# A change to a kernel

A Trainium2 kernel in Tile for eight cores. Each change is traced through the code before it is run; then its result is given, and at the end why.

## The inputs

From the reference program:

~~~python
D_MODEL = 1024
BATCH = 1
SEQ = 512
DEPTH = 2
MEM_LEN = 256
D_FF = 2816
D_CONV = 512
CONV_WIDTH = 31
D_SGU = 512
SGU_GROUPS = 4
SGU_CHUNK = 128
SGU_GROUP_DIM = D_SGU // SGU_GROUPS
NSA_HEADS = 8
NSA_KV_GROUPS = 2
NSA_HEADS_PER_GROUP = NSA_HEADS // NSA_KV_GROUPS
NSA_HEAD_DIM = 64
CMP_LEN = 32
CMP_STRIDE = 16
SEL_BLOCK = 64
TOP_N = 16
WINDOW = 512
Q_BLOCK = 128
X_HEADS = 4
X_HEAD_DIM = 128
N_BRANCHES = 3
NEG_INF = -1e30
FORCE_SCORE = 1e4
EPS = 1e-6
COLS_CONV = 2 * D_CONV
COLS_SGU = 2 * D_SGU
COLS_Q = NSA_HEADS * NSA_HEAD_DIM
COLS_KV = 3 * 2 * NSA_KV_GROUPS * NSA_HEAD_DIM
COLS_NSA_GATE = NSA_HEADS * 3
COLS_MERGE = N_BRANCHES * D_MODEL
IN_COLS = COLS_CONV + COLS_SGU + COLS_Q + COLS_KV + COLS_NSA_GATE + COLS_MERGE
SPLITS = [COLS_CONV,
          COLS_CONV + COLS_SGU,
          COLS_CONV + COLS_SGU + COLS_Q,
          COLS_CONV + COLS_SGU + COLS_Q + COLS_KV,
          COLS_CONV + COLS_SGU + COLS_Q + COLS_KV + COLS_NSA_GATE]
~~~

The reference program's inputs, by name, type and shape, before any split over the cores:

~~~text
x: bfloat16 [1, 512, 1024]
mem: bfloat16 [1, 256, 1024]
norm_ffn1: bfloat16 [2, 1024]
ffn1_wi: bfloat16 [2, 1024, 5632]
ffn1_wo: bfloat16 [2, 2816, 1024]
norm_mix: bfloat16 [2, 1024]
w_in: bfloat16 [2, 1024, 6424]
conv_w: bfloat16 [2, 31, 512]
conv_b: bfloat16 [2, 512]
conv_ln_g: bfloat16 [2, 512]
conv_ln_b: bfloat16 [2, 512]
conv_out: bfloat16 [2, 512, 1024]
sgu_norm: bfloat16 [2, 512]
sgu_ws: bfloat16 [2, 4, 128, 128]
sgu_b: bfloat16 [2, 4, 128]
sgu_out: bfloat16 [2, 512, 1024]
nsa_q_norm: bfloat16 [2, 64]
nsa_k_norm: bfloat16 [2, 3, 64]
cmp_pe: bfloat16 [2, 2, 32, 64]
cmp_w1: bfloat16 [2, 2, 2048, 64]
cmp_w2: bfloat16 [2, 2, 64, 64]
nsa_out: bfloat16 [2, 512, 1024]
w_out: bfloat16 [2, 1024, 1024]
norm_xattn: bfloat16 [2, 1024]
mem_norm: bfloat16 [2, 1024]
xq: bfloat16 [2, 1024, 512]
xkv: bfloat16 [2, 1024, 1024]
xq_norm: bfloat16 [2, 128]
xk_norm: bfloat16 [2, 128]
xo: bfloat16 [2, 512, 1024]
norm_ffn2: bfloat16 [2, 1024]
ffn2_wi: bfloat16 [2, 1024, 5632]
ffn2_wo: bfloat16 [2, 2816, 1024]
~~~

## The kernel

This version passes the check below. Parts that the changes do not touch are left out, as marked.

~~~python
import ml_dtypes
import numpy as np
import concourse.bass as bass
from concourse import mybir
from concourse.kernels.custom_comms.mesh import (
    tile_mesh_allgather_device,
    tile_mesh_alltoall_device,
)
A = mybir.ActivationFunctionType
OP = mybir.AluOpType
AX = mybir.AxisListType
BF = mybir.dt.bfloat16
# ... lines 13 to 18 stand in the diff
TH = 256
TS = 32
EPS = 1e-6
# ... lines 22 to 35 left out
def _tables():
# ... lines 37 to 45 left out
    id2 = np.concatenate([np.eye(64), np.eye(64)], 0).astype(np.float32)
# ... lines 47 to 51 left out
        rows[h, 0] = sl * 256 * (pos // 256)
        rows[h, 1] = sl * (pos % 256)
    return tab, rows
# ... lines 55 to 61 stand in the diff
    pid = nc.sync.partition_id()
    pools = {}
    import contextlib
    with contextlib.ExitStack() as st:
        def sb(name, bufs=1):
            return st.enter_context(tc.sbuf_pool(name=name, bufs=bufs))
        cp = sb("const")
        wp = sb("weights")
        stp = sb("state")
        ap = sb("act", 1)
        xp = sb("xchg", 1)
        sm = sb("small", 2)
        rq = sb("rsqrt", 1)
        ps_mm = st.enter_context(tc.psum_pool(name="ps_mm", bufs=3))
        ps_s = st.enter_context(tc.psum_pool(name="ps_s", bufs=1))
# ... lines 77 to 83 stand in the diff
            return ps_x.tile([128, 512], F32, name=name, tag="sm")
        def small16(name, dt=HF):
            return ps_x.tile([128, 1024], dt, name=name, tag="sm")
        def rsq(out, x, eps, scale=1.0):
            P, n = out.shape[0], out.shape[1]
# ... lines 89 to 99 stand in the diff
        dma(out=tab[:], in_=tab_d[:, :])
        ident, dmask, triu = tab[:, 0:128], tab[:, 128:256], tab[:, 256:384]
        cmask, id2, validb = tab[:, 384:512], tab[:, 512:576], tab[:, 576:580]
# ... lines 103 to 119 left out
        gT = [{} for _ in range(L)]
        for l in range(L):
            for key, rws, width in (("a", G1R, 128), ("b", G2R, 64)):
# ... lines 123 to 132 left out
                pt = small16(f"gps{key}{l}", BF)
# ... lines 134 to 148 left out
            wi = wp.tile([128, 8, 704], BF, name=f"wi{which}_{l}", tag="wi", bufs=2)
            wo = wp.tile([128, 3, 1024], BF, name=f"wo{which}_{l}", tag="wo", bufs=2)
# ... lines 151 to 160 left out
        def load_mid(l):
            w = {}
            win = ins["w_in"]
            wch = wp.tile([128, 8, 704], BF, name=f"wch{l}", tag="wch")
            wtk = wp.tile([128, 8, 387], BF, name=f"wtk{l}", tag="wtk")
            def cols(dst, o, off, n):
                dma(out=dst[:, :, o:o + n], in_=win[l, :, bass.ds(off, n)].rearrange("(k p) n -> p k n", p=128))
            kv = 2560
            grp = (pid // 4) * 64
            cols(wtk, 0, pid * 64 + 2048, 64)
            cols(wtk, 64, grp + kv + 2 * 128, 64)
            cols(wtk, 128, grp + kv + 4 * 128, 64)
            cols(wtk, 192, pid * 3 + 3328, 3)
            cols(wtk, 195, grp + kv + 3 * 128, 64)
# ... lines 175 to 190 stand in the diff
            dma(out=pe[:], in_=ins["cmp_pe"][l].rearrange("i l d -> (i l) d"))
            cwr = wp.tile([16, 128], BF, name=f"cwr{l}", tag="cwr")
            V.memset(cwr[:], 0.0)
            dma(out=cwr[0:15, :].rearrange("i (e c) -> i e c", e=2), in_=ins["conv_w"][l, 0:30, :].rearrange("(i e) c -> i e c", e=2))
            dma(out=cwr[15:16, 0:64], in_=ins["conv_w"][l, 30:31, :])
            wsr = wp.tile([128, 128], BF, name=f"wsr{l}", tag="wsr")
            dma(out=wsr[:], in_=ins["sgu_ws"][l, bass.ds(pid // 2, 1)].rearrange("a t s -> (a t) s"))
            sbr = wp.tile([1, 128], BF, name=f"sbr{l}", tag="sbr")
# ... lines 199 to 207 stand in the diff
                t_ = w3[:, i] if i < 3 else xo[:]
                for kk in range(0, 4, 2):
                    dma(out=t_[:, kk:kk + 2, :], in_=ins[nm][l, kk * 128:(kk + 2) * 128, :].rearrange("(k p) n -> p k n", p=128))
                w[nm] = t_
            wout = wp.tile([128, 8, 1024], BF, name=f"wout{l}", tag="wout")
            for kk in range(0, 8, 2):
                dma(out=wout[:, kk:kk + 2, :], in_=ins["w_out"][l, kk * 128:(kk + 2) * 128, :].rearrange("(k p) n -> p k n", p=128))
            w["w_out"] = wout
            xq = wp.tile([128, 8, 512], BF, name=f"xq{l}", tag="xq")
            for kk in range(0, 8, 4):
                dma(out=xq[:, kk:kk + 4, :], in_=ins["xq"][l, kk * 128:(kk + 4) * 128, :].rearrange("(k p) n -> p k n", p=128))
            w["xq"] = xq
        def prep_mid(l, w):
            pt = small16(f"cwps{l}", BF)
            PE.transpose(pt[:, 0:16], w["cwr"][:, :], ident[:16, :16])
            cwT = wp.tile([128, 16], F32, name=f"cwT{l}", tag="cwT")
# ... lines 224 to 230 stand in the diff
            wsT = wp.tile([128, 128], BF, name=f"wsT{l}", tag="wsT")
            V.tensor_tensor(wsT[:], pt[:, 0:128], triu, op=OP.mult)
# ... lines 233 to 244 stand in the diff
        qT = stp.tile([66, T], HF, name="qT")
        kT = [stp.tile([66, T], HF, name=f"kT{i}") for i in range(2)]
        kcT = stp.tile([66, 32], HF, name="kcT")
        V.memset(qT[64:66, :], 1.0)
        qA = stp.tile([128, T], HF, name="qA")
        kA = [stp.tile([128, T], HF, name=f"kA{i}") for i in range(2)]
        kcA = stp.tile([128, 32], HF, name="kcA")
        for i in range(2):
            dma(out=kT[i][64:66, :], in_=rows_d[bass.ds(pid, 1), :, 0:512].rearrange("a r n -> (a r) n"))
# ... lines 254 to 260 stand in the diff
        wffn[0, 1] = load_ffn(0, 1)
        for h in range(2):
            pt = small16(f"xps{h}", BF)
            for ct in range(8):
# ... lines 265 to 273 stand in the diff
                mm(p[:, 0:TS], ones_d[:], sq[:, ct, :], ct == 0, ct == 7)
            rs = sm.tile([128, TS], F32, name="rs", tag="rs")
            rsq(rs[:], p[:, 0:TS], EPS)
            def view(t_):
                return t_[:].rearrange("p (t c) -> p c t", c=8) if tok else t_[:].rearrange("p (c t) -> p c t", c=8)
# ... lines 279 to 282 left out
            V.tensor_tensor(hg[:], hg[:], bc(rs[:], 1, [128, 8, TS]), op=OP.mult)
            S.copy(view(n), hg[:])
            nl = xp.tile([128, 8 * TS], HF, name="nshl", tag=f"nshl{h}")
            V.tensor_tensor(view(nl), hg[:], view(n), op=OP.subtract)
            return n, nl
# ... lines 288 to 307 stand in the diff
                    for k in range(8):
                        for i, n_ in enumerate(na):
# ... lines 310 to 316 stand in the diff
                    V.tensor_tensor(hh[:sz, m, :], u[:sz], p[:sz, TH:2 * TH], op=OP.mult)
                else:
                    V.tensor_tensor(u[:sz], u[:sz], p[:sz, TH:2 * TH], op=OP.mult)
                    S.copy(hh[:sz, m, :], u[:sz])
                    V.tensor_tensor(hs[1][:sz, m, :], u[:sz], hh[:sz, m, :], op=OP.subtract)
            if hl:
                ys, yr = xl[h]
            else:
                ys = xp.tile([128, 8, 8, TS], HF, name="ys", tag=f"ys{h}")[:]
                yr = xp.tile([128, 8, 8 * TS], HF, name="yr", tag=f"yr{h}")[:]
            for cp_ in range(4):
                p = bank("fyp")
                for e in range(2):
                    ct = 2 * cp_ + e
                    for m, (o, sz) in enumerate(MT):
                        for i, h_ in enumerate(hs):
                            mm(p[:, e * TH:(e + 1) * TH], wo[:sz, m, ct * 128:(ct + 1) * 128], h_[:sz, m, :],
                               m == 0 and i == 0, m == 2 and i == len(hs) - 1)
                dst = ys[:, :, 2 * cp_:2 * cp_ + 2, :].rearrange("p s c t -> p c s t")
                srcp = p[:, :].rearrange("p (c s t) -> p c s t", c=2, s=8)
                if cp_ % 2 == 0:
# ... lines 338 to 344 stand in the diff
                    V.tensor_tensor(yr[:, 0:w_], yr[:, 0:w_], yr[:, w_:2 * w_], op=OP.add)
                V.scalar_tensor_tensor(hf, yr[:, 0], 0.25, hf, op0=OP.mult, op1=OP.add)
            else:
                p = small("yrp")
# ... lines 349 to 351 left out
        def mix_gates(h, na, w):
            gs = mixs[h][:, 0]
            for b in range(3):
                p = bank("gp")
                for k in range(8):
# ... lines 357 to 363 stand in the diff
            S.activation(x2[:P, 0:n], x, A.Square)
            inner = ap.tile([128, 256], F32, name="gin", tag="u", bufs=2)
            V.scalar_tensor_tensor(inner[:P, 0:n], x2[:P, 0:n], 1.0 / 0.044715, x, op0=OP.add, op1=OP.mult)
            th = x2
# ... lines 368 to 380 left out
        def mix_in(l, h, na, w):
            r = {}
            t0 = h * TH
# ... lines 384 to 387 left out
            gate = sm.tile([128, 2, 3], F32, name="gate", tag=f"gate{h}")
            vg = ap.tile([128, 2, 64], F32, name="vg", tag=f"vg{h}")
            vss = sm.tile([128, 2], F32, name="vss", tag=f"vss{h}")
            for j in range(2):
                tt = 2 * h + j
# ... lines 393 to 396 left out
                sq = ap.tile([128, 3, 64], F32, name="qsq", tag="qsq")
# ... lines 398 to 406 left out
                if tt == 0:
                    V.tensor_tensor(gate[:, j, 0:1], gate[:, j, 0:1], validb[:, 0:1], op=OP.mult)
                S.copy(vtk[:, tt].rearrange("p a d -> p (a d)"), p[:, 195:323])
                gelu2(vg[:, j, :], p[:, 323:387], 128, 64)
                vsq = ap.tile([128, 64], F32, name="vsq", tag="vsq")
# ... lines 412 to 418 stand in the diff
                pt = small("qkps")
                for j in range(2):
                    PE.transpose(pt[:64, j * 128:(j + 1) * 128], qk[:, j, i, :], id32[:])
                put_qk(dst, dA, cs, pt[:64, 0:256], gain, hl, i == 0)
            pa = bank("pa")
            for e in range(2):
# ... lines 425 to 435 stand in the diff
                    mm(pu[:64, 0:TH], w["ch"][:, k, 256:320], n_[:, :, k], k == 0 and i == 0, k == 7 and i == nn - 1)
            ug = ap.tile([64, TH], F32, name="ug", tag=f"ug{h}")
            gelu2(ug[:], pu[:64, 0:TH], 64, TH)
            r["ug"] = ug
            return r
        def mix_branch(l, h, r, w):
            g = gT[l]
            t0 = h * TH
            bs = mixs[h][0:64, 1]
            hl = l == 0
            nb, b0 = NBLK[h], BLK0[h]
            pc = small("cps")
# ... lines 448 to 454 stand in the diff
            for i in range(2):
                V.tensor_scalar(hid[:, i, 0:nb], pc[:64, i * 32:i * 32 + nb], w["peb"][:, i:i + 1], None, op0=OP.add)
                S.activation(cth[:, i, 0:nb], hid[:, i, 0:nb], A.Tanh, scale=0.5)
                V.scalar_tensor_tensor(hb[:, i, 0:nb], cth[:, i, 0:nb], 1.0, hid[:, i, 0:nb], op0=OP.add, op1=OP.mult)
            pk = small("ckp")
            for i in range(2):
                mm(pk[:nb, i * 64:(i + 1) * 64], hb[:, i, 0:nb], w["cw2"][:, i, :])
            V.tensor_scalar(vc[h][:nb, :], pk[:nb, 64:128], 0.5, None, op0=OP.mult)
# ... lines 463 to 469 left out
            pt = small("kcps")
# ... lines 471 to 473 left out
            for j in range(2):
                tt = 2 * h + j
                ln = (tt + 1) * 128
                q_ = qT[:, tt * 128:(tt + 1) * 128]
                ps = ps_s.tile([128, 2, 512], F32, name="sc", tag="sc")
# ... lines 479 to 485 left out
                if hl:
                    mm(pcs[:, 0:nbt], qA[:, tt * 128:(tt + 1) * 128], kcA[:, 0:nbt], False, False)
                mm(pcs[:, 0:nbt], ident, cmask[:, tt * 32:tt * 32 + nbt], False, True)
                nm = sm.tile([128, 3], F32, name="nm", tag="nm")
# ... lines 490 to 515 stand in the diff
                pTc = ap.tile([16, 2, 128], HF, name="pTcs", tag="pTcs", bufs=2)
                for hh_ in range(h + 1):
                    V.tensor_copy(pTc[:NBLK[hh_], hh_, :], ptc[:NBLK[hh_], hh_ * 128:(hh_ + 1) * 128])
                po = small("po")
                first = True
                for hh_ in range(h + 1):
                    mm(po[:64, 0:128], vc[hh_][:NBLK[hh_], :], pTc[:NBLK[hh_], hh_, :], first, False)
# ... lines 523 to 529 stand in the diff
                mm(pcv[:64, 0:TH], w["cdg"][:, i, :], hp[:, t0 + 2 * i:t0 + 2 * i + TH], i == 0, i == 15)
            V.tensor_scalar(bs[:, :, 0, :], pcv[:64, 0:TH].rearrange("p (s t) -> p s t", s=8), 0.5, g["conv_b"], op0=OP.mult, op1=OP.add)
            vst = sm.tile([128, 2], F32, name="vst", tag="vst")
            V.tensor_reduce(vst[:], r["vsa"][:].rearrange("p r j -> p j r"), axis=AX.X, op=OP.add)
# ... lines 534 to 536 left out
            for j in range(2):
                vn = ap.tile([128, 64], HF, name="vn", tag="vn", bufs=2)
                V.scalar_tensor_tensor(vn[:], r["vg"][:, j, :], vrs[:, j:j + 1], w["sgn"][:], op0=OP.mult, op1=OP.mult)
                mm(pm[:64, j * 128:(j + 1) * 128], vn[:], w["wsT"][:], True, False)
                mm(pm[:64, j * 128:(j + 1) * 128], ones_x[0:1, 0:64], w["sbr"][0:1, :], False, True)
            V.scalar_tensor_tensor(bs[:, :, 1, :], r["ug"][:].rearrange("p (s t) -> p s t", s=8), 0.5,
# ... lines 543 to 549 stand in the diff
            xc = br[:, :, 0, :]
# ... lines 551 to 561 stand in the diff
                mm(p2[:64, 0:TS], ones_c[0:64, 0:64], sq[:, r_, :], r_ == 0, r_ == 7)
            rs = sm.tile([64, TS], F32, name="lrs", tag="lrs")
            rsq(rs[:], p2[:64, 0:TS], EPS, 64.0)
            V.tensor_tensor(xm[:], xm[:], bc(rs[:], 1, [64, 8, TS]), op=OP.mult)
            V.tensor_tensor(xm[:], xm[:], bc(g["conv_ln_g"], 2, [64, 8, TS]), op=OP.mult)
# ... lines 567 to 580 stand in the diff
                    for k in range(4):
                        mm(p[:, ct * TS:(ct + 1) * TS], w[nm][:, k, ct * 128:(ct + 1) * 128], bx[:, b, k, :], k == 0, k == 3)
                V.scalar_tensor_tensor(ms[:, min(b, 1)], gv[:, :, b, :], 1.0, p[:, 0:8 * TS].rearrange("p (c t) -> p c t", c=8),
# ... lines 584 to 590 stand in the diff
                for k in range(8):
                    mm(p[:, ct * TS:(ct + 1) * TS], w["w_out"][:, k, ct * 128:(ct + 1) * 128], mb[:, k, :], k == 0, k == 7)
            hf = hT[h][:].rearrange("p c t -> p (c t)")
            V.scalar_tensor_tensor(hf, p[:, 0:8 * TS], 0.5, hf, op0=OP.mult, op1=OP.add)
        def xattn(l, h, w):
# ... lines 596 to 598 left out
            ns = [n_[:].rearrange("p (c t) -> p c t", c=8) for n_ in norm_shard(h, g["norm_xattn"], hl=hl) if n_ is not None]
            p = bank("xqp")
            for hd in range(4):
                for k in range(8):
# ... lines 603 to 619 stand in the diff
            s_ = small("xs")
            for hd in range(4):
                o_ = s_[hd * 32:(hd + 1) * 32, 0:256]
                c_ = slice(hd * TS, (hd + 1) * TS)
                mm(o_, qx[:, c_], KT[:, hd, :], True, not hl)
                if hl:
                    mm(o_, ql[:, c_], KT[:, hd, :], False, False)
# ... lines 627 to 649 stand in the diff
                for hd in range(4):
                    mm(py[:, ct * TS:(ct + 1) * TS], w["xo"][:, hd, ct * 128:(ct + 1) * 128], oT[:, hd * TS:(hd + 1) * TS], hd == 0, hd == 3)
            hf = hT[h][:].rearrange("p c t -> p (c t)")
            V.tensor_tensor(hf, py[:, 0:8 * TS], hf, op=OP.add)
        mem = [None, None]
# ... lines 655 to 661 stand in the diff
            memr = sc2[:, 0:2048].rearrange("p (m d) -> p m d", m=2)
# ... lines 663 to 676 stand in the diff
            for m in range(2):
                V.tensor_scalar(memn[:, m, :], memr[:, m, :], mrs[:, m:m + 1], None, op0=OP.mult)
            for c4 in range(0, 8, 2):
                pt = small("memps")
                for c in range(2):
                    for m in range(2):
                        PE.transpose(pt[:, c * 256 + m * 128:c * 256 + (m + 1) * 128], memn[:, m, (c4 + c) * 128:(c4 + c + 1) * 128], id32[:])
# ... lines 684 to 706 stand in the diff
                    rs = ap.tile([128, 256], F32, name="kmrs", tag="u", bufs=2)
                    for c in range(2):
                        rsq(rs[:, c * 128:(c + 1) * 128], p2[:, c * 128:(c + 1) * 128], 128 * EPS, 64.0)
                    V.scalar_tensor_tensor(rs[:], src, gT[l]["xqk"][:, 1:2], rs[:], op0=OP.mult, op1=OP.mult)
# ... lines 711 to 713 left out
                for m in range(2):
                    pt = small("vmps")
# ... lines 716 to 719 left out
        lo_t = wp.tile([128, 2, 8, 8 * TS], HF, name="nlo", tag="wi", bufs=2)
        na = [ag_norm(h, gT[0]["norm_ffn1"], lo=lo_t) for h in range(2)]
        xs3 = wp.tile([128, 6, 2048], BF, name="xscr3", tag="w3")
        xs1 = wp.tile([128, 2, 2048], BF, name="xscr1", tag="xo")
# ... lines 724 to 772 stand in the diff
~~~

## The check

Each version is built for the chip and then run in the instruction-level simulator with its race detector on. The run must end, and the outputs must be finite and agree with the reference within bounds. A version can fail by a data race, a semaphore race, a deadlock, NaN or inf, wrong values, a read of memory that it has not written, or a refusal by the build. The simulator fills memory that was never written with NaN and refuses most reads of bytes that still belong to an earlier tile. Tile gives a tile its slot at its first write; tiles of one tag take their slots in the order in which the code first writes them, while other ready work may be reordered; a deadlock over slots is found when the kernel is built.

## Change 1, to the kernel above

~~~diff
--- before.py
+++ after.py
@@ -13,6 +13,10 @@
 HF = mybir.dt.float16
 F32 = mybir.dt.float32
 I32 = mybir.dt.int32
+RS_M = 1.5856994809035072e9
+RS_A = -3.320374383509904
+RS_B = 4.953648754356055
+RS_S = 6.934214796974336
 RG = [list(range(8))]
 L = 2
 T = 512
@@ -55,7 +59,14 @@
 def kernel(tc, ins, outs):
     nc = tc.nc
     V, S, PE, G = nc.vector, nc.scalar, nc.tensor, nc.gpsimd
-    dma = nc.sync.dma_start
+    gate = [None]
+    def dma(out, in_):
+        i_ = nc.sync.dma_start(out=out, in_=in_)
+        if gate[0] is not None:
+            tc.add_manual_dep(i_.ins, gate[0].ins.name,
+                              mybir.DependencyInfo(mybir.DependencyClass.Sync, mybir.DependencyReason.DATA),
+                              reason="weight loads yield to the first exchange")
+        return i_
     tab_np, rows_np = _tables()
     tab_d = nc.inline_tensor(tab_np.astype(ml_dtypes.bfloat16), name="tabs")
     rows_d = nc.inline_tensor(rows_np.astype(np.float16), name="alibi_rows")
@@ -77,7 +88,7 @@
         ps_t = st.enter_context(tc.psum_pool(name="ps_t", bufs=1))
         ps_x = st.enter_context(tc.psum_pool(name="ps_x", bufs=2))
         def mm(out, lhsT, rhs, start=True, stop=True):
-            PE.matmul(out, lhsT=lhsT, rhs=rhs, start=start, stop=stop)
+            return PE.matmul(out, lhsT=lhsT, rhs=rhs, start=start, stop=stop)
         def bank(name):
             return ps_mm.tile([128, 512], F32, name=name, tag="mm")
         def small(name, dt=F32):
@@ -89,11 +100,13 @@
             xe = rq.tile([128, n], F32, name="rqx", tag=f"rqx{n}")[:P]
             t_ = rq.tile([128, n], F32, name="rqt", tag=f"rqt{n}")[:P]
             V.tensor_scalar(xe, x, scale, eps, op0=OP.mult, op1=OP.add)
-            V.tensor_scalar(out.bitcast(I32), xe.bitcast(I32), -0.5, float(0x5F3759DF), op0=OP.mult, op1=OP.add)
-            for _ in range(2):
-                V.scalar_tensor_tensor(t_, out, -0.5, out, op0=OP.mult, op1=OP.mult)
-                V.tensor_tensor(t_, t_, xe, op=OP.mult)
-                V.scalar_tensor_tensor(out, t_, 1.5, out, op0=OP.add, op1=OP.mult)
+            V.tensor_scalar(out.bitcast(I32), xe.bitcast(I32), -0.5, RS_M, op0=OP.mult, op1=OP.add)
+            V.scalar_tensor_tensor(t_, out, RS_S, out, op0=OP.mult, op1=OP.mult)
+            V.tensor_tensor(t_, t_, xe, op=OP.mult)
+            V.scalar_tensor_tensor(t_, t_, RS_A, t_, op0=OP.add, op1=OP.mult)
+            V.scalar_tensor_tensor(out, t_, RS_B, out, op0=OP.add, op1=OP.mult)
+        def ST(h):
+            return h
         def bc(ap_, axis, shape):
             return ap_.unsqueeze(axis).to_broadcast(shape)
         tab = cp.tile([128, 4 * 128 + 64 + 4], BF, name="tab")
@@ -175,16 +188,13 @@
             cols(wtk, 259, grp + kv + 5 * 128, 64)
             cols(wtk, 323, pid * 64 + 1536, 64)
             cols(wch, 0, grp + kv, 64)
-            cols(wch, 64, pid * 64, 64)
-            cols(wch, 128, grp + kv + 128, 64)
+            cols(wch, 64, grp + kv + 128, 64)
+            cols(wch, 128, pid * 64, 64)
             cols(wch, 192, pid * 64 + 512, 64)
             cols(wch, 256, pid * 64 + 1024, 64)
             for b in range(3):
                 cols(wch, 320 + b * 128, pid * 128 + 3352 + b * 1024, 128)
             w["ch"], w["tk"] = wch, wtk
-            cw1 = wp.tile([64, 2, 32, 64], BF, name=f"cw1_{l}", tag="cw1")
-            for i in range(2):
-                dma(out=cw1[:, i], in_=ins["cmp_w1"][l, i].rearrange("(l d) j -> d l j", d=64))
             cw2 = wp.tile([64, 2, 64], BF, name=f"cw2_{l}", tag="cw2")
             dma(out=cw2[:], in_=ins["cmp_w2"][l].rearrange("i j d -> j i d"))
             pe = wp.tile([64, 64], BF, name=f"pe{l}", tag="pe")
@@ -199,9 +209,13 @@
             dma(out=sbr[:], in_=ins["sgu_b"][l, bass.ds(pid // 2, 1), :])
             sgn = wp.tile([128, 64], BF, name=f"sgn{l}", tag="sgn")
             dma(out=sgn[:], in_=ins["sgu_norm"][l:l + 1, :].to_broadcast([128, 64]))
-            w.update(cw1=cw1, cw2=cw2, pe=pe, cwr=cwr, wsr=wsr, sbr=sbr, sgn=sgn)
+            w.update(cw2=cw2, pe=pe, cwr=cwr, wsr=wsr, sbr=sbr, sgn=sgn)
             return w
         def load_mid_b(l, w):
+            cw1 = wp.tile([128, 32, 64], BF, name=f"cw1_{l}", tag="cw1")
+            for i in range(2):
+                dma(out=cw1[i * 64:(i + 1) * 64], in_=ins["cmp_w1"][l, i].rearrange("(l d) j -> d l j", d=64))
+            w["cw1"] = cw1
             w3 = wp.tile([128, 3, 4, 1024], BF, name=f"w3_{l}", tag="w3")
             xo = wp.tile([128, 4, 1024], BF, name=f"xo{l}", tag="xo")
             for i, nm in enumerate(("conv_out", "sgu_out", "nsa_out", "xo")):
@@ -224,7 +238,7 @@
             V.tensor_copy(cwT[:], pt[:, 0:16])
             cdg = wp.tile([128, 16, 64], BF, name=f"cdg{l}", tag="cdg")
             for i in range(16):
-                G.tensor_scalar(cdg[:, i, :], id2, cwT[:, i:i + 1], None, op0=OP.mult)
+                V.tensor_scalar(cdg[:, i, :], id2, cwT[:, i:i + 1], None, op0=OP.mult)
             w["cdg"] = cdg
             pt = small16(f"wsps{l}", BF)
             PE.transpose(pt[:, 0:128], w["wsr"][:, :], ident)
@@ -233,12 +247,13 @@
             w["wsT"] = wsT
             pt = small16(f"peps{l}", BF)
             PE.transpose(pt[:64, 0:64], w["pe"][:, :], ident[:64, :64])
-            peT = wp.tile([64, 64], BF, name=f"peT{l}", tag="peT")
-            V.tensor_copy(peT[:], pt[:64, 0:64])
+            peT = wp.tile([128, 32], BF, name=f"peT{l}", tag="peT")
+            for i in range(2):
+                V.tensor_copy(peT[i * 64:(i + 1) * 64], pt[:64, i * 32:(i + 1) * 32])
             pb = small(f"pebps{l}")
             for i in range(2):
                 for q in range(32):
-                    mm(pb[:64, i:i + 1], w["cw1"][:, i, q, :], peT[:, i * 32 + q:i * 32 + q + 1], q == 0, q == 31)
+                    mm(pb[:64, i:i + 1], w["cw1"][i * 64:(i + 1) * 64, q, :], peT[i * 64:(i + 1) * 64, q:q + 1], q == 0, q == 31)
             peb = wp.tile([64, 2], F32, name=f"peb{l}", tag="peb")
             V.tensor_copy(peb[:], pb[:64, 0:2])
             w["peb"] = peb
@@ -254,7 +269,7 @@
         dma(out=kcT[64:66, :], in_=rows_d[bass.ds(pid, 1), :, 512:544].rearrange("a r n -> (a r) n"))
         hp = stp.tile([128, 544], HF, name="hp")
         V.memset(hp[:], 0.0)
-        kvc = stp.tile([64, 2, T], HF, name="kvc")
+        kvc = stp.tile([128, T], HF, name="kvc")
         vtk = stp.tile([128, 4, 2, 64], HF, name="vtk")
         vc = [stp.tile([16, 64], HF, name=f"vc{h}") for h in range(2)]
         wffn = {}
@@ -265,9 +280,9 @@
                 PE.transpose(pt[:, ct * TS:(ct + 1) * TS], xin[h][:, ct * 128:(ct + 1) * 128], ident[:TS, :TS])
             V.tensor_copy(hT[h][:].rearrange("p c t -> p (c t)"), pt[:, 0:8 * TS])
         def norm_shard(h, g, tok=False, hl=False):
-            sq = ap.tile([128, 8, TS], HF, name="sq", tag="sq")
+            sq = ap.tile([128, 8, TS], HF, name="sq", tag=f"sq{h}")
             S.activation(sq[:], hT[h][:], A.Square, scale=0.125)
-            hg = ap.tile([128, 8, TS], F32, name="hg", tag="hg")
+            hg = ap.tile([128, 8, TS], F32, name="hg", tag=f"hg{h}")
             V.tensor_tensor(hg[:], hT[h][:], bc(g, 2, [128, 8, TS]), op=OP.mult)
             p = small("nps")
             for ct in range(8):
@@ -288,20 +303,21 @@
         def ag_norm(h, g, tok=False, lo=None):
             n, nl = norm_shard(h, g, tok, lo is not None)
             na = xp.tile([128, 8, 8 * TS], HF, name="nall", tag=f"nall{h}")
-            tile_mesh_allgather_device(tc, na[:], n[:], "R P F -> S P R F", replica_groups=RG)
+            tile_mesh_allgather_device(tc, na[:], n[:], "R P F -> S P R F", replica_groups=RG, stream=ST(h))
             res = [na[:]]
             if lo is not None:
-                tile_mesh_allgather_device(tc, lo[:, h], nl[:], "R P F -> S P R F", replica_groups=RG)
+                tile_mesh_allgather_device(tc, lo[:, h], nl[:], "R P F -> S P R F", replica_groups=RG, stream=ST(h))
                 res.append(lo[:, h])
             if tok:
                 return [r.rearrange("p r (t c) -> p (r t) c", c=8) for r in res]
             return [r.rearrange("p r (c t) -> p r c t", c=8) for r in res]
+        first = []
         def ffn(h, na, wi, wo, xl=None):
             hl = xl is not None
             hh = ap.tile([128, 3, TH], HF, name="hh", tag=f"hh{h}")
             hs = [hh]
             if hl:
-                hs.append(ap.tile([128, 3, TH], HF, name="hhl", tag="pr", bufs=2))
+                hs.append(xp.tile([128, 3, TH], HF, name="hhl", tag=f"ys{h}"))
             for m, (o, sz) in enumerate(MT):
                 p = bank("ffp")
                 for half in range(2):
@@ -310,7 +326,8 @@
                             mm(p[:sz, half * TH:(half + 1) * TH], wi[:, k, half * 352 + o:half * 352 + o + sz],
                                n_[:, :, k, :], k == 0 and i == 0, k == 7 and i == len(na) - 1)
                 th = ap.tile([128, TH], F32, name="th", tag="th", bufs=2)
-                S.activation(th[:sz], p[:sz, 0:TH], A.Tanh, scale=0.5)
+                i_ = S.activation(th[:sz], p[:sz, 0:TH], A.Tanh, scale=0.5)
+                first.append(i_)
                 u = ap.tile([128, TH], F32, name="u", tag="u", bufs=2)
                 V.scalar_tensor_tensor(u[:sz], th[:sz], 1.0, p[:sz, 0:TH], op0=OP.add, op1=OP.mult)
                 if not hl:
@@ -338,7 +355,7 @@
                     S.copy(dst, srcp)
                 else:
                     V.tensor_copy(dst, srcp)
-            tile_mesh_alltoall_device(tc, yr, ys.rearrange("p s c t -> p s (c t)"), replica_groups=RG)
+            tile_mesh_alltoall_device(tc, yr, ys.rearrange("p s c t -> p s (c t)"), replica_groups=RG, stream=ST(h))
             hf = hT[h][:].rearrange("p c t -> p (c t)")
             if hl:
                 for w_ in (4, 2, 1):
@@ -357,7 +374,7 @@
                     mm(p[:, 0:TH], w["ch"][:, k, 320 + b * 128:448 + b * 128], na[0][:, :, k], k == 0, k == 7)
                 S.activation(gs[:, :, b, :], p[:, 0:TH].rearrange("p (s t) -> p s t", s=8), A.Tanh, scale=0.5)
             gr = mixr[h][:, 0]
-            tile_mesh_alltoall_device(tc, gr, gs.rearrange("p s b t -> p s (b t)"), replica_groups=RG)
+            tile_mesh_alltoall_device(tc, gr, gs.rearrange("p s b t -> p s (b t)"), replica_groups=RG, stream=ST(h))
             return gr
         def gelu2(out, x, P, n):
             x2 = ap.tile([128, 256], F32, name="gx2", tag="th", bufs=2)
@@ -412,7 +429,7 @@
                 S.activation(vsq[:], vg[:, j, :], A.Square, accum_out=vss[:, j:j + 1])
             r["gate"] = gate
             vsa = xp.tile([128, 8, 2], F32, name="vsa", tag=f"vsa{h}")
-            tile_mesh_allgather_device(tc, vsa[:], vss[:], "R P F -> S P R F", replica_groups=RG)
+            tile_mesh_allgather_device(tc, vsa[:], vss[:], "R P F -> S P R F", replica_groups=RG, stream=ST(h))
             r["vg"], r["vsa"] = vg, vsa
             cs = slice(t0, t0 + TH)
             for i, (dst, dA, gain) in enumerate(((qT, qA, g["nsa_q_norm"]), (kT[0], kA[0], g["kg8"][:, 1:2]), (kT[1], kA[1], g["kg8"][:, 2:3]))):
@@ -425,11 +442,11 @@
                 for k in range(8):
                     for i, n_ in enumerate(na):
                         mm(pa[:, e * TH:(e + 1) * TH], w["ch"][:, k, e * 128:(e + 1) * 128], n_[:, :, k], k == 0 and i == 0, k == 7 and i == nn - 1)
-            S.copy(kvc[:, :, t0:t0 + TH], pa[0:64, :].rearrange("p (e t) -> p e t", e=2))
+            S.copy(kvc[:, t0:t0 + TH], pa[:, 0:TH])
             th = ap.tile([128, TH], F32, name="cth", tag="u", bufs=2)
-            S.activation(th[64:128], pa[64:128, TH:2 * TH], A.Tanh, scale=0.5)
-            V.scalar_tensor_tensor(hp[0:64, 30 + t0:30 + t0 + TH], th[64:128], 1.0, pa[64:128, 0:TH], op0=OP.add, op1=OP.mult)
-            V.scalar_tensor_tensor(hp[64:128, 29 + t0:29 + t0 + TH], th[64:128], 1.0, pa[64:128, 0:TH], op0=OP.add, op1=OP.mult)
+            S.activation(th[0:64], pa[64:128, TH:2 * TH], A.Tanh, scale=0.5)
+            V.scalar_tensor_tensor(hp[0:64, 30 + t0:30 + t0 + TH], th[0:64], 1.0, pa[0:64, TH:2 * TH], op0=OP.add, op1=OP.mult)
+            V.scalar_tensor_tensor(hp[64:128, 29 + t0:29 + t0 + TH], th[0:64], 1.0, pa[0:64, TH:2 * TH], op0=OP.add, op1=OP.mult)
             pu = bank("pu")
             for k in range(8):
                 for i, n_ in enumerate(na):
@@ -448,7 +465,7 @@
             for i in range(2):
                 for q in range(32):
                     st_ = 16 * b0 + q
-                    mm(pc[:64, i * 32:i * 32 + nb], w["cw1"][:, i, q, :], kvc[:, i, st_:st_ + 16 * (nb - 1) + 1:16], q == 0, q == 31)
+                    mm(pc[:64, i * 32:i * 32 + nb], w["cw1"][i * 64:(i + 1) * 64, q, :], kvc[i * 64:(i + 1) * 64, st_:st_ + 16 * (nb - 1) + 1:16], q == 0, q == 31)
             hid = sm.tile([64, 2, 16], F32, name="hid", tag="hid")
             cth = sm.tile([64, 2, 16], F32, name="cmt", tag="cmt")
             hb = sm.tile([64, 2, 16], HF, name="hb", tag="hb")
@@ -490,26 +507,26 @@
                 V.tensor_reduce(nm[:, 1:3], ps[:, :, 0:ln], axis=AX.X, op=OP.max, negate=True)
                 V.tensor_reduce(nm[:, 0:1], pcs[:, 0:nbt], axis=AX.X, op=OP.max, negate=True)
                 su = sm.tile([128, 3], F32, name="su", tag="su")
-                pr = ap.tile([128, 2, 512], HF, name="pr", tag="pr", bufs=2)
+                pr = [ap.tile([128, 512], HF, name="pr", tag="pr", bufs=3) for _ in range(2)]
                 prc = ap.tile([128, 32], HF, name="prc", tag="prc", bufs=2)
                 S.activation(prc[:, 0:nbt], pcs[:, 0:nbt], A.Exp, bias=nm[:, 0:1], accum_out=su[:, 0:1])
                 for i in range(2):
-                    S.activation(pr[:, i, 0:ln], ps[:, i, 0:ln], A.Exp, bias=nm[:, 1 + i:2 + i], accum_out=su[:, 1 + i:2 + i])
+                    S.activation(pr[i][:, 0:ln], ps[:, i, 0:ln], A.Exp, bias=nm[:, 1 + i:2 + i], accum_out=su[:, 1 + i:2 + i])
                 ws = sm.tile([128, 3], F32, name="ws", tag="ws")
                 V.reciprocal(ws[:], su[:])
                 V.tensor_tensor(ws[:], ws[:], r["gate"][:, j, :], op=OP.mult)
                 dg = ap.tile([128, 3, 128], HF, name="dg", tag="dg", bufs=2)
                 for i in range(3):
                     V.tensor_scalar(dg[:, i, :], ident, ws[:, i:i + 1], None, op0=OP.mult)
-                pTs = ap.tile([128, 2, 512], HF, name="pTs", tag="pTs", bufs=2)
+                pTs = [ap.tile([128, 512], HF, name="pTs", tag="pTs", bufs=3) for _ in range(2)]
                 for i in range(2):
                     pt2 = ps_t.tile([128, 512], F32, name="pT", tag="pT")
                     for s_ in range(tt + 1):
-                        mm(pt2[:, s_ * 128:(s_ + 1) * 128], pr[:, i, s_ * 128:(s_ + 1) * 128], dg[:, 1 + i, :])
+                        mm(pt2[:, s_ * 128:(s_ + 1) * 128], pr[i][:, s_ * 128:(s_ + 1) * 128], dg[:, 1 + i, :])
                     if i == 0:
-                        V.tensor_copy(pTs[:, i, 0:ln], pt2[:, 0:ln])
+                        V.tensor_copy(pTs[i][:, 0:ln], pt2[:, 0:ln])
                     else:
-                        S.copy(pTs[:, i, 0:ln], pt2[:, 0:ln])
+                        S.copy(pTs[i][:, 0:ln], pt2[:, 0:ln])
                 ptc = small("pTc")
                 for hh_ in range(h + 1):
                     mm(ptc[:NBLK[hh_], hh_ * 128:(hh_ + 1) * 128], prc[:, BLK0[hh_]:BLK0[hh_] + NBLK[hh_]], dg[:, 0, :])
@@ -523,7 +540,7 @@
                     first = False
                 for i in range(2):
                     for s_ in range(tt + 1):
-                        mm(po[:64, 0:128], vtk[:, s_, i, :], pTs[:, i, s_ * 128:(s_ + 1) * 128], False, i == 1 and s_ == tt)
+                        mm(po[:64, 0:128], vtk[:, s_, i, :], pTs[i][:, s_ * 128:(s_ + 1) * 128], False, i == 1 and s_ == tt)
                 S.copy(bs[:, 4 * j:4 * j + 4, 2, :], po[:64, 0:128].rearrange("p (s t) -> p s t", s=4))
             pcv = bank("pcv")
             for i in range(16):
@@ -543,7 +560,7 @@
                                    pm[:64, 0:TH].rearrange("p (s t) -> p s t", s=8), op0=OP.mult, op1=OP.mult)
             br = mixr[h][0:64, 1].rearrange("p r (b t) -> p r b t", b=3)
             tile_mesh_alltoall_device(tc, mixr[h][0:64, 1], bs.rearrange("p s b t -> p s (b t)"),
-                                      replica_groups=RG)
+                                      replica_groups=RG, stream=ST(h))
             return br
         def mix_out(l, h, br, gr, w):
             g = gT[l]
@@ -551,11 +568,11 @@
             p = small("lnp")
             for r_ in range(8):
                 mm(p[:64, 0:TS], ones_c[0:64, 0:64], br[:, r_, 0, :], r_ == 0, r_ == 7)
-            xm = ap.tile([64, 8, TS], F32, name="xm", tag="hg")
+            xm = ap.tile([64, 8, TS], F32, name="xm", tag=f"hg{h}")
             mu = sm.tile([64, TS], F32, name="mu", tag="mu")
             V.tensor_copy(mu[:], p[:64, 0:TS])
             V.tensor_tensor(xm[:], xc, bc(mu[:], 1, [64, 8, TS]), op=OP.subtract)
-            sq = ap.tile([64, 8, TS], HF, name="lsq", tag="sq")
+            sq = ap.tile([64, 8, TS], HF, name="lsq", tag=f"sq{h}")
             S.activation(sq[:], xm[:], A.Square, scale=0.125)
             p2 = small("lnp2")
             for r_ in range(8):
@@ -567,14 +584,14 @@
             V.tensor_tensor(xm[:], xm[:], bc(g["conv_ln_b"], 2, [64, 8, TS]), op=OP.add)
             th = ap.tile([64, 8, TS], F32, name="lth", tag="th", bufs=2)
             S.activation(th[:], xm[:], A.Tanh, scale=0.5)
-            bx = ap.tile([128, 3, 4, TS], HF, name="bx", tag="bx")
+            bx = ap.tile([128, 3, 4, TS], HF, name="bx", tag=f"bx{h}")
             for e in range(2):
                 V.scalar_tensor_tensor(bx[e * 64:(e + 1) * 64, 0], th[:, e::2, :], 1.0, xm[:, e::2, :], op0=OP.add, op1=OP.mult)
                 for b in range(1, 3):
                     eng = S.copy if e == 0 else V.tensor_copy
                     eng(bx[e * 64:(e + 1) * 64, b], br[:, e::2, b, :])
             gv = gr.rearrange("p c (b t) -> p c b t", b=3)
-            ms = ap.tile([128, 2, 8, TS], F32, name="ms", tag="ms")
+            ms = ap.tile([128, 2, 8, TS], F32, name="ms", tag=f"ms{h}")
             for b, nm in enumerate(("conv_out", "sgu_out", "nsa_out")):
                 p = bank("yp")
                 for ct in range(8):
@@ -584,7 +601,7 @@
                                        op0=OP.add, op1=OP.mult)
                 if b == 1:
                     V.scalar_tensor_tensor(ms[:, 0], ms[:, 0], 0.5, ms[:, 1], op0=OP.mult, op1=OP.add)
-            mb = ap.tile([128, 8, TS], HF, name="mb", tag="mb")
+            mb = ap.tile([128, 8, TS], HF, name="mb", tag=f"mb{h}")
             V.tensor_tensor(mb[:], ms[:, 0], ms[:, 1], op=OP.add)
             p = bank("wop")
             for ct in range(8):
@@ -603,17 +620,17 @@
                     for i, n_ in enumerate(ns):
                         mm(p[:, hd * TS:(hd + 1) * TS], w["xq"][:, k, hd * 128:(hd + 1) * 128], n_[:, k, :],
                            k == 0 and i == 0, k == 7 and i == len(ns) - 1)
-            sq = ap.tile([128, 128], HF, name="xsq", tag="xsq")
+            sq = ap.tile([128, 128], HF, name="xsq", tag=f"xsq{h}")
             S.activation(sq[:], p[:, 0:128], A.Square, scale=0.125)
             p2 = small("xn")
             mm(p2[:, 0:128], ones_x[:], sq[:])
             rs = sm.tile([128, 128], F32, name="xrs", tag="xrs")
             rsq(rs[:], p2[:, 0:128], 128 * EPS, 64.0)
-            qx = ap.tile([128, 128], HF, name="qx", tag="qx")
+            qx = ap.tile([128, 128], HF, name="qx", tag=f"qx{h}")
             if hl:
                 V.scalar_tensor_tensor(rs[:], p[:, 0:128], g["xqk"][:, 0:1], rs[:], op0=OP.mult, op1=OP.mult)
                 S.copy(qx[:], rs[:])
-                ql = ap.tile([128, 128], HF, name="ql", tag="ql")
+                ql = ap.tile([128, 128], HF, name="ql", tag=f"ql{h}")
                 V.tensor_tensor(ql[:], rs[:], qx[:], op=OP.subtract)
             else:
                 V.scalar_tensor_tensor(qx[:], p[:, 0:128], g["xqk"][:, 0:1], rs[:], op0=OP.mult, op1=OP.mult)
@@ -627,23 +644,23 @@
                     mm(o_, qx[:, c_], KL[:, hd, :], False, True)
             nm = sm.tile([128, 1], F32, name="xnm", tag="xnm")
             V.tensor_reduce(nm[:], s_[:, 0:256], axis=AX.X, op=OP.max, negate=True)
-            pr = ap.tile([128, 256], HF, name="xpr", tag="xpr")
+            pr = ap.tile([128, 256], HF, name="xpr", tag=f"xpr{h}")
             su = sm.tile([128, 1], F32, name="xsu", tag="xsu")
             S.activation(pr[:], s_[:, 0:256], A.Exp, bias=nm[:], accum_out=su[:])
             ri = sm.tile([128, 1], F32, name="xri", tag="xri")
             V.reciprocal(ri[:], su[:])
-            dg = ap.tile([128, 128], HF, name="xdg", tag="xdg")
+            dg = ap.tile([128, 128], HF, name="xdg", tag=f"xdg{h}")
             V.tensor_scalar(dg[:], ident, ri[:], None, op0=OP.mult)
             pt = small("xpt")
             for m in range(2):
                 mm(pt[:, m * 128:(m + 1) * 128], pr[:, m * 128:(m + 1) * 128], dg[:])
-            pT = ap.tile([128, 256], HF, name="xpT", tag="xpT")
+            pT = ap.tile([128, 256], HF, name="xpT", tag=f"xpT{h}")
             V.tensor_copy(pT[:], pt[:, 0:256])
             po = small("xo")
             for hd in range(4):
                 for m in range(2):
                     mm(po[:, hd * TS:(hd + 1) * TS], VM[:, m, hd, :], pT[:, m * 128 + hd * TS:m * 128 + (hd + 1) * TS], m == 0, m == 1)
-            oT = ap.tile([128, 128], HF, name="xoT", tag="xoT")
+            oT = ap.tile([128, 128], HF, name="xoT", tag=f"xoT{h}")
             V.tensor_copy(oT[:], po[:, 0:128])
             py = bank("xyp")
             for ct in range(8):
@@ -655,7 +672,7 @@
         def mem_prep():
             sc = wp.tile([128, 8, 1024], BF, name="memscr", tag="wout")
             sc2 = wp.tile([128, 4096], BF, name="memscr2", tag="xq")
-            sc3 = wp.tile([128, 4096], BF, name="memscr3", tag="cw1")
+            sc3 = wp.tile([128, 2048], BF, name="memscr3", tag="cw1")
             memn = sc[:, 0:4].rearrange("p a n -> p (a n)").bitcast(F32).rearrange("p (m d) -> p m d", m=2)
             kva = sc[:, 0:4].rearrange("p a n -> p (a n)").bitcast(F32).rearrange("p (r m) -> p r m", r=8)
             mT = sc[:, 4:8].rearrange("p a n -> p (a n)").bitcast(F32).rearrange("p (c m) -> p c m", c=8)
@@ -663,14 +680,12 @@
             mlo = sc2[:, 0:2048].bitcast(HF).rearrange("p (c m) -> p c m", c=8)
             mhi = sc2[:, 2048:4096].bitcast(HF).rearrange("p (c m) -> p c m", c=8)
             xkvs = [sc3[:, 1024 * l:1024 * (l + 1)].rearrange("p (k n) -> p k n", k=8) for l in range(L)]
-            kvs = sc3[:, 2048:2560].bitcast(F32)
-            mf = sc3[:, 2560:3072].bitcast(F32)
             dma(out=memr, in_=ins["mem"][0].rearrange("(m p) d -> p m d", p=128))
             for l in range(L):
                 dma(out=xkvs[l], in_=ins["xkv"][l].rearrange("(k p) n -> p k n", p=128))
             mss = sm.tile([128, 2], F32, name="mss", tag="mss")
             for m in range(2):
-                sq = ap.tile([128, 1024], BF, name="memsq", tag="pTs", bufs=2)
+                sq = xp.tile([128, 1024], BF, name="memsq", tag=f"yr{m}")
                 S.activation(sq[:], memr[:, m, :], A.Square, accum_out=mss[:, m:m + 1])
             mrs = sm.tile([128, 2], F32, name="mrs", tag="mrs")
             rsq(mrs[:], mss[:], EPS, 1.0 / 1024)
@@ -684,23 +699,24 @@
                 S.copy(mT[:, c4:c4 + 2, :].rearrange("p c m -> p (c m)"), pt[:, 0:512])
             for l in range(L):
                 for c in range(8):
-                    G.tensor_scalar(mf, mT[:, c, :], gT[l]["mem_norm"][:, c:c + 1], None, op0=OP.mult)
-                    G.tensor_copy(mhi[:, c, :], mf)
+                    gm = gT[l]["mem_norm"][:, c:c + 1]
+                    S.activation(mhi[:, c, :], mT[:, c, :], A.Copy, scale=gm)
                     if l == 0:
-                        G.tensor_tensor(mlo[:, c, :], mf, mhi[:, c, :], op=OP.subtract)
+                        V.scalar_tensor_tensor(mlo[:, c, :], mT[:, c, :], gm, mhi[:, c, :], op0=OP.mult, op1=OP.subtract)
                 p = small("kvp")
                 mm_ = [mhi, mlo] if l == 0 else [mhi]
                 for k in range(8):
                     for i, m_ in enumerate(mm_):
                         mm(p[:, 0:256], xkvs[l][:, k, :], m_[:, k, :], k == 0 and i == 0, k == 7 and i == len(mm_) - 1)
-                S.copy(kvs, p[:, 0:256])
-                tile_mesh_allgather_device(tc, kva, kvs, "R P F -> S P R F", replica_groups=RG)
+                kvs = ap.tile([128, 256], F32, name="kvs", tag="th", bufs=2)
+                S.copy(kvs[:], p[:, 0:256])
+                tile_mesh_allgather_device(tc, kva, kvs[:], "R P F -> S P R F", replica_groups=RG, stream=None)
                 KT = stp.tile([128, 4, 256], HF, name=f"KT{l}")
                 KL = stp.tile([128, 4, 256], HF, name=f"KL{l}") if l == 0 else None
                 VM = stp.tile([128, 2, 4, 128], HF, name=f"VM{l}")
                 for hd in range(4):
                     src = kva[:, hd, :]
-                    sq = ap.tile([128, 256], HF, name="kmsq", tag="pTs", bufs=2)
+                    sq = ap.tile([128, 256], HF, name="kmsq", tag="pTs", bufs=3)
                     S.activation(sq[:], src, A.Square, scale=0.125)
                     p2 = small("kmn")
                     mm(p2[:, 0:256], ones_x[:], sq[:])
@@ -724,49 +740,68 @@
         fl = [xs3[:, 0:2], xs3[:, 2:4], xs3[:, 4:6], xs1[:]]
         fl = [f.rearrange("p a n -> p (a n)").bitcast(F32) for f in fl]
         xl = [(fl[2 * h].rearrange("p (s c t) -> p s c t", s=8, c=8), fl[2 * h + 1].rearrange("p (s n) -> p s n", s=8)) for h in range(2)]
-        mem_prep()
-        wm = load_mid(0)
-        for l in range(L):
-            if l > 0:
-                na = [ag_norm(h, gT[l]["norm_ffn1"]) for h in range(2)]
-            for h in range(2):
-                ffn(h, na[h], *wffn[l, 1], xl=xl if l == 0 else None)
+        wm = [None, None]
+        rr, gr, br, mixs, mixr = [None] * 2, [None] * 2, [None] * 2, [None] * 2, [None] * 2
+        def f1(l, h):
+            ffn(h, na[h], *wffn[l, 1], xl=xl if l == 0 else None)
+            if (l, h) == (0, 0):
+                gate[0] = first[0]
+                wm[0] = load_mid(0)
+            na[h] = ag_norm(h, gT[l]["norm_mix"], True, lo=lo_t if l == 0 else None)
+        def m1(l, h):
+            mixs[h] = xp.tile([128, 2, 8, 3, TS], HF, name="mixs", tag=f"ys{h}")
+            mixr[h] = xp.tile([128, 2, 8, 3 * TS], HF, name="mixr", tag=f"yr{h}")
+            rr[h] = mix_in(l, h, na[h], wm[l])
+            gr[h] = mix_gates(h, na[h], wm[l])
+        def m2(l, h):
+            br[h] = mix_branch(l, h, rr[h], wm[l])
+        def m3(l, h):
+            mix_out(l, h, br[h], gr[h], wm[l])
+            xattn(l, h, wm[l])
+            na[h] = ag_norm(h, gT[l]["norm_ffn2"])
+        def f2(l, h):
+            ffn(h, na[h], *wffn[l, 2])
             if l == 0:
-                load_mid_b(0, wm)
-            prep_mid(l, wm)
-            na = [ag_norm(h, gT[l]["norm_mix"], True, lo=lo_t if l == 0 else None) for h in range(2)]
-            mixs = [xp.tile([128, 2, 8, 3, TS], HF, name="mixs", tag=f"ys{h}") for h in range(2)]
-            mixr = [xp.tile([128, 2, 8, 3 * TS], HF, name="mixr", tag=f"yr{h}") for h in range(2)]
-            rr = [None, None]
-            gr = [None, None]
-            br = [None, None]
-            for h in range(2):
-                rr[h] = mix_in(l, h, na[h], wm)
-                gr[h] = mix_gates(h, na[h], wm)
-            if l == 0:
+                na[h] = ag_norm(h, gT[1]["norm_ffn1"])
+            else:
+                final(h)
+        def hook(name, l):
+            if (name, l) == ("f1", 0):
                 wffn[0, 2] = load_ffn(0, 2)
+            elif (name, l) == ("m1", 0):
                 wffn[1, 1] = load_ffn(1, 1)
-            for h in range(2):
-                br[h] = mix_branch(l, h, rr[h], wm)
-            for h in range(2):
-                mix_out(l, h, br[h], gr[h], wm)
-                xattn(l, h, wm)
-            if l == 0:
-                wm = load_mid(1)
-                load_mid_b(1, wm)
-            na = [ag_norm(h, gT[l]["norm_ffn2"]) for h in range(2)]
-            for h in range(2):
-                ffn(h, na[h], *wffn[l, 2])
-            if l == 0:
+            elif (name, l) == ("m2", 0):
+                wm[1] = load_mid(1)
+            elif (name, l) == ("m3", 0):
+                load_mid_b(1, wm[1])
+            elif (name, l) == ("f2", 0):
+                prep_mid(1, wm[1])
                 wffn[1, 2] = load_ffn(1, 2)
-        for h in range(2):
-            hb = ap.tile([128, 8, TS], BF, name="hbf", tag="sq")
+        def final(h):
+            hb = ap.tile([128, 8, TS], BF, name="hbf", tag=f"sq{h}")
             V.tensor_copy(hb[:], hT[h][:])
             oo = xp.tile([TS, 1024], BF, name="oo", tag=f"nall{h}")
             pt = small16("ops", BF)
             for ct in range(8):
                 PE.transpose(pt[:TS, ct * 128:(ct + 1) * 128], hb[:, ct, :], ident)
-            V.tensor_copy(oo[:], pt[:TS, :])
+            S.copy(oo[:], pt[:TS, :])
             oa = wp.tile([TS, 8, 1024], BF, name="oa", tag=("wout", "w3")[h])
-            tile_mesh_allgather_device(tc, oa[:], oo[:], "R P F -> S P R F", replica_groups=RG)
+            tile_mesh_allgather_device(tc, oa[:], oo[:], "R P F -> S P R F", replica_groups=RG, stream=ST(h))
             dma(out=outs[0][0, h * TH:(h + 1) * TH, :].rearrange("(r p) d -> p r d", p=TS), in_=oa[:])
+        seq = [(nm, f, l) for l in range(L) for nm, f in (("f1", f1), ("m1", m1), ("m2", m2), ("m3", m3), ("f2", f2))]
+        LAG = 1
+        for i in range(len(seq) + LAG):
+            if i < len(seq):
+                nm, f, l = seq[i]
+                if (nm, l) == ("m3", 0):
+                    pass
+                f(l, 0)
+            if i >= LAG:
+                nm, f, l = seq[i - LAG]
+                f(l, 1)
+                hook(nm, l)
+            if i == 0:
+                mem_prep()
+                load_mid_b(0, wm[0])
+                gate[0] = None
+                prep_mid(0, wm[0])
~~~

### Trace

1. Hunks in order.
 - Constants `RS_*`: no memory.
 - `dma` becomes a function that adds a Sync edge to `gate[0]`.
 - `mm` returns its instruction. `rsq` has a new polynomial on the same tiles `xe`, `t_`, `out`. `ST(h)` gives a stream number.
 - `load_mid`: wch columns 64 and 128 swap. cw1 moves to `load_mid_b` as `[128, 32, 64]`, tag `cw1`.
 - `prep_mid`: cdg moves to V. peT becomes `[128, 32]`. The pb matmuls take partitions `i*64`.
 - kvc becomes `[128, T]`. Tags `sq`, `hg`, `bx`, `ms`, `mb` and the xattn tags go per half.
 - hhl moves to tag `ys{h}`. `first` collects activations. Exchanges take `stream=`.
 - mix_in: new pa layout, th on partitions 0-63. mix_branch: pc from the stacked cw1. pr and pTs become two tiles each, bufs 3.
 - mem_prep: sc3 halves, memsq goes to `yr{m}`, mf and kvs leave sc3, G operations go to S and V.
 - The driver: f1, m1, m2, m3, f2 with LAG 1. mem_prep and load_mid_b(0) run at i == 0. `final` uses S.copy.

2. Names. `gate` inside mix_in is a local sm tile and `first = True` inside mix_branch is local, so the closures used by `dma` and `ffn` keep the lists. `mixs`, `mixr`, `gr`, `br` are lists bound in kernel before any stage runs, and m1 fills index h before `mix_gates` reads `mixs[h][:, 0]`. This closes.

3. rsq. t = S·y², then t·x, then (t+A)·t, then (t+B)·y. With u = x·y² this gives y·(S²u² + A·S·u + B). At u = 1 with the raw guess scaled by c this need not be 1, since the magic constant 1.5857e9 differs from 0x5F3759DF = 1.5974635e9 by 1.18e7. A difference of 1.18e7 over 2^23 is about 1.4 binades, so y is about 0.38 of the true value and u about 0.145. Then S·u ≈ 1.0, the polynomial is 1.0 − 3.32 + 4.954 ≈ 2.63, and 2.63·0.38 ≈ 1.0. The constants agree.

4. wch and kvc. Columns 0-63 hold cmp k and 64-127 now hold cmp v, so `pa[:, 0:TH]` is k on partitions 0-63 and v on 64-127, which `kvc[:, t0:t0 + TH]` takes whole. For e = 1, partitions 0-63 are the conv columns and 64-127 the conv gate columns. Tanh reads `pa[64:128, TH:2 * TH]` and the product reads `pa[0:64, TH:2 * TH]`. The values match the earlier layout. cw1 rows `i*64` match kvc rows `i*64`.

5. pb and pc. Does `mm(pc[:64, i * 32:i * 32 + nb], w["cw1"][i * 64:(i + 1) * 64, q, :], ...)` keep to one row tile? For i = 0 it contracts partitions 0-63, for i = 1 partitions 64-127, and both write partitions 0-63 of one bank. The Trainium skill's Tile table apart, its PSUM page states that TensorE writes from different row tiles into one bank and quadrant collide, and that software must order them. The boundary is q = 31 of i = 0 followed by q = 0 of i = 1, with queue order only. That stays open as a possible bank conflict at run time.

6. Per-half tags. hhl on `ys{h}` is released after the ffn's last matmul, and in layer 0's first ffn ys itself lives in xl, so mixs on `ys{h}` simply follows it. memsq on `yr{m}` ends at the Square, before mixr. pr, with three slots and two tiles per j, is freed by the transposing matmuls of the same j. These close.

7. The scratch tiles under the new order. `xs3` has tag `w3`, `xs1` has tag `xo`, one slot each in wp. The pairs are `xl[h] = (fl[2 * h], fl[2 * h + 1])`: half 0 uses xs3[:, 0:2] and xs3[:, 2:4], half 1 uses xs3[:, 4:6] and xs1.
 Code order of accesses: i = 0 runs f1(0, 0), so xs3 is first written there. Then mem_prep, then `load_mid_b(0, wm[0])`, then prep_mid. At i = 1 m1(0, 0) runs, then f1(0, 1).
 Question for `w3`: w3_0 is first written in load_mid_b and must follow the release of xs3, whose last accessor is ffn(0, 1). m1(0, 0) and ffn(0, 1) read none of w3_0, so by itself that is a wait that ends.

8. Question for `xo`: which tile is written first? The only writer of xs1 is `tile_mesh_alltoall_device(tc, yr, ...)` in ffn(0, 1), at i = 1. The printed lines between its `tile()` call and that point only build views, and mem_prep uses tags wout, xq and cw1. `dma(out=t_[:, kk:kk + 2, :], ...)` with `t_ = xo[:]` in load_mid_b(0) comes at i = 0. A slot goes to a tile at its first write, in code order, so xo0 takes the single `xo` slot and xscr1 must wait for xo0's release.
 xo0 is read in `mm(py[...], w["xo"][:, hd, ...], oT...)` in xattn(0, 0) and xattn(0, 1), which m3 runs at i = 3 and i = 4. xattn(0, 1) works on hT[1] and on the exchanges of half 1, all downstream of `V.scalar_tensor_tensor(hf, yr[:, 0], 0.25, hf, ...)` in ffn(0, 1), which reads xscr1. So ffn(0, 1) waits for xattn(0, 1), and xattn(0, 1) waits for ffn(0, 1). The earlier order ran both ffn halves before load_mid_b(0), which put xscr1 first. A cycle follows.

9. Remaining places. sc3 at `[128, 2048]` holds both xkvs of 1024, and mem_prep precedes cw1_0 in tag `cw1`, so that order holds. `mhi` from S and `mlo` from V with scalar `gm` are legal operands in SBUF. The `wi` order, with nlo and load_ffn(0, 2) in the hook after f1(0, 1), waits only for earlier readers.

10. Weighing. The row-tile conflict of step 5 is possible and needs a run. The `xo` cycle of step 8 holds on every schedule, as slot order within a tag is code order, and it is found when the kernel is built. The forecast is a deadlock over the `xo` slot.

Verdict before the run: it deadlocks (chance of passing: 4 in 100).

### Result

The version deadlocked.

~~~text
concourse.bass_interp.DeadlockException: Deadlock detected!
Tile w3_0_924 (needed by I-926, InstDMACopy from kernel.py::64) is waiting for a slot of tag 'w3' of pool 'weights' (bufs=1); all of that tag's slots are held by xscr3_330.
Tile xscr1_331 (needed by I-1434, InstRemoteDMABroadcastHostgenTriggerAnt from custom_comms/mesh.py::135) is waiting for a slot of tag 'xo' of pool 'weights' (bufs=1); all of that tag's slots are held by xo0_925.
Tile cw2_1_2655 (needed by I-2656, InstDMACopy from kernel.py::64) is waiting for a slot of tag 'cw2' of pool 'weights' (bufs=1); all of that tag's slots are held by cw2_0_537.
Tile sgn1_2667 (needed by I-2668, InstDMACopy from kernel.py::64) is waiting for a slot of tag 'sgn' of pool 'weights' (bufs=1); all of that tag's slots are held by sgn0_549.
Tile cw1_1_3247 (needed by I-3248, InstDMACopy from kernel.py::64) is waiting for a slot of tag 'cw1' of pool 'weights' (bufs=1); all of that tag's slots are held by cw1_0_921.
Tile xq1_3265 (needed by I-3266, InstDMACopy from kernel.py::64) is waiting for a slot of tag 'xq' of pool 'weights' (bufs=1); all of that tag's slots are held by xq0_939.
Tile wout1_3260 (needed by I-3261, InstDMACopy from kernel.py::64) is waiting for a slot of tag 'wout' of pool 'weights' (bufs=1); all of that tag's slots are held by wout0_934.
Tile wi1_1_1942 (needed by I-1944, InstDMACopy from kernel.py::64) is waiting for a slot of tag 'wi' of pool 'weights' (bufs=2); all of that tag's slots are held by nlo_247, wi2_0_1483.
Tile wo2_1_3662 (needed by I-3667, InstDMACopy from kernel.py::64) is waiting for a slot of tag 'wo' of pool 'weights' (bufs=2); all of that tag's slots are held by wo1_1_1943, wo2_0_1484.
If the tiles on a line above must be live at the same time, raise bufs= for their tag or give some of them another tag.
[cut]
~~~

## Trying a fix

Step 8 found it: xscr1_331, first written by the exchange of ffn(0, 1), waits on xo0_925, whose readers in xattn(0, 1) need that exchange. xscr3_330 holding w3_0_924 follows, as ffn(0, 1) reads it too. Loading xo0 after f1(0, 1) and before m2(0, 0) restores the order.

~~~diff
--- before.py
+++ after.py
@@ -768,4 +768,6 @@
         def hook(name, l):
             if (name, l) == ("f1", 0):
+                load_mid_b(0, wm[0])
+                prep_mid(0, wm[0])
                 wffn[0, 2] = load_ffn(0, 2)
             elif (name, l) == ("m1", 0):
@@ -803,5 +805,3 @@
             if i == 0:
                 mem_prep()
-                load_mid_b(0, wm[0])
                 gate[0] = None
-                prep_mid(0, wm[0])
~~~

The hook runs after ffn(0, 1) has written xscr1, so xo0 waits only for finished scratch reads. cw1_0 still follows memscr3, and prep_mid(0) still precedes m2(0, 0). No tile is added. m1(0, 0) now runs before both calls; its printed lines use only w["ch"], and the left-out ones likely add only w["tk"]. A fault hidden behind the deadlock, such as a race between the two exchange streams, is the larger risk. Chance of passing: 77 in 100.

The patched version failed with a data race.

~~~text
concourse.bass_interp.WorkerRaceCondition: Worker process crashed during simulation: 1 (exit code 1), 2 (exit code 1), 3 (exit code 1), 4 (exit code 1), 5 (exit code 1), 6 (exit code 1), 7 (exit code 1), 8 (exit code 1)
Worker 1 raised bass_rust.PsumBankConflict: PSUM bank conflict (core 0): PE WRITE(pebps0_1416) and the earlier PE WRITE(pebps0_1416) both use PSUM bank 6, partitions 0-31, and nothing orders them: the earlier instruction is PE instruction #1116 and engine PE is only synchronized with PE instructions through #1020. PSUM collision: two Tensor Engine matmuls from different row tiles (stationary operands at SBUF partitions 0 and 64, tiling mode 64x64) write the same PSUM bank quadrant (partitions 0-63 and 0-63) without ordering. The PE array runs different row tiles of one tiling mode concurrently [cut]
[cut]
~~~

### A second try, on top of the first

The xo deadlock is gone, and the simulation reaches a fault it hid, which step 5 left open. Both PE writes named are to pebps0_1416, bank 6. The change stacked cw1, so the 32 matmuls of i = 0 contract partitions 0-63 and those of i = 1 partitions 64-127: row tiles 0 and 64. Both groups write partitions 0-63 of one bank; the disjoint columns do not help. PE is synchronized only through #1020, and the earlier write is #1116, so no wait that covers it lies between. The Trainium skill's PSUM page asks software to order such row tiles. The message is cut after that. The cps matmuls of mix_branch have the same pair of row tiles in pc, so they need the same repair. A PSUM tile per i keeps the stacked cw1 and kvc and puts the groups in different banks.

~~~diff
--- before.py
+++ after.py
@@ -251,10 +251,11 @@
             for i in range(2):
                 V.tensor_copy(peT[i * 64:(i + 1) * 64], pt[:64, i * 32:(i + 1) * 32])
-            pb = small(f"pebps{l}")
+            pb = [small(f"pebps{l}") for _ in range(2)]
             for i in range(2):
                 for q in range(32):
-                    mm(pb[:64, i:i + 1], w["cw1"][i * 64:(i + 1) * 64, q, :], peT[i * 64:(i + 1) * 64, q:q + 1], q == 0, q == 31)
+                    mm(pb[i][:64, i:i + 1], w["cw1"][i * 64:(i + 1) * 64, q, :], peT[i * 64:(i + 1) * 64, q:q + 1], q == 0, q == 31)
             peb = wp.tile([64, 2], F32, name=f"peb{l}", tag="peb")
-            V.tensor_copy(peb[:], pb[:64, 0:2])
+            for i in range(2):
+                V.tensor_copy(peb[:, i:i + 1], pb[i][:64, i:i + 1])
             w["peb"] = peb
         qT = stp.tile([66, T], HF, name="qT")
@@ -462,14 +463,14 @@
             hl = l == 0
             nb, b0 = NBLK[h], BLK0[h]
-            pc = small("cps")
+            pc = [small("cps") for _ in range(2)]
             for i in range(2):
                 for q in range(32):
                     st_ = 16 * b0 + q
-                    mm(pc[:64, i * 32:i * 32 + nb], w["cw1"][i * 64:(i + 1) * 64, q, :], kvc[i * 64:(i + 1) * 64, st_:st_ + 16 * (nb - 1) + 1:16], q == 0, q == 31)
+                    mm(pc[i][:64, i * 32:i * 32 + nb], w["cw1"][i * 64:(i + 1) * 64, q, :], kvc[i * 64:(i + 1) * 64, st_:st_ + 16 * (nb - 1) + 1:16], q == 0, q == 31)
             hid = sm.tile([64, 2, 16], F32, name="hid", tag="hid")
             cth = sm.tile([64, 2, 16], F32, name="cmt", tag="cmt")
             hb = sm.tile([64, 2, 16], HF, name="hb", tag="hb")
             for i in range(2):
-                V.tensor_scalar(hid[:, i, 0:nb], pc[:64, i * 32:i * 32 + nb], w["peb"][:, i:i + 1], None, op0=OP.add)
+                V.tensor_scalar(hid[:, i, 0:nb], pc[i][:64, i * 32:i * 32 + nb], w["peb"][:, i:i + 1], None, op0=OP.add)
                 S.activation(cth[:, i, 0:nb], hid[:, i, 0:nb], A.Tanh, scale=0.5)
                 V.scalar_tensor_tensor(hb[:, i, 0:nb], cth[:, i, 0:nb], 1.0, hid[:, i, 0:nb], op0=OP.add, op1=OP.mult)
~~~

Each row tile now writes its own bank, and a slot is reused only after V has read it, which orders the next PE write. Tag sm in ps_x has bufs=2, exactly the two tiles live at once; pk waits for the reads of pc, which need no further slot, so no cycle arises. PSUM and SBUF totals stay. Faults in the streams or in later stages remain unseen, and weigh most. Chance of passing: 76 in 100.

The patched version passed the check.

The run confirms both cures together; the patched version was not run on a chip. The patch cures the fault: loads follow the scratch's first writes, and each row tile has its own bank. The `pc` hunk was not tested alone. The first try gives up issuing layer 0's `cw1`, `w3`, `xo`, `wout` and `xq` loads and `prep_mid` before `m1(0, 0)`, and those loads no longer carry the edge to `gate[0]`. By the slot rule only the `xo` load had to move: `xscr3` is first written in `f1(0, 0)`, so the wait of `w3_0` ends with `ffn(0, 1)` once `xscr1` has its slot. The first forecast guesses at left-out uses of `w["tk"]`.

## Why change 1 failed

The deciding rule, stated in the check: a tile takes its slot at its first write, and tiles of one tag are first written in code order. In the first kernel both halves of layer 0's first `ffn` preceded `load_mid_b(0, wm)`, so both scratch tiles came first.

The second fault has its own rule: Tile leaves two TensorE writes to one bank of one PSUM tile in queue order, which does not order different row tiles of one tiling mode that write the same bank quadrant. The first kernel kept both halves of `cw1` on partitions 0-63, one row tile.

On a chip. The build stops while the instructions are being ordered, so no program exists and nothing reaches a chip.

The trace in hindsight. The forecast was right, by the true cause: step 8 decided it, and step 7 holds in that the `w3` wait closes no cycle by itself.

Step 3 is false in "1.5974635e9": 0x5F3759DF is 1597463007, about 1.597463e9; the difference 1.18e7 and the result stand. Step 8 is false in "The only writer of xs1": `V.tensor_tensor(yr[:, 0:w_], ...)` writes it too, later; the exchange remains the first writer.

The doubt of step 5, two row tiles writing one bank, was sound: the build stopped before it, and the first try's run reported it for `pb`. The patched version does not have it, since `pb` and `pc` become one `small` tile per `i`. No deciding step rested on left-out lines.

To carry over. When a change interleaves halves or moves a weight load, list for each tag with fewer slots than tiles the first writes in the new code order, scratch tiles included. Then check that the tile holding the slot can be released without work that needs the waiting one. When a change stacks operands over partitions so that matmuls of different row tiles would write one bank and quadrant, give each row tile its own PSUM tile, or put a wait between their writes.
